# A change to a kernel

A Trainium2 kernel in Tile. Each change is traced through the code before it is run; then its result is given, and at the end why.

## The inputs

From the reference program:

~~~python
D_MODEL = 1024
BATCH = 1
SEQ = 512
DEPTH = 2
N_MIXERS = 2
N_S5_LAYERS = (DEPTH + 1) // 2
N_ATTN_LAYERS = DEPTH // 2
S5_GROUP = 16
S5_GROUPS = D_MODEL // S5_GROUP
S5_STATE = 64
S5_DT_MIN = 1e-3
S5_DT_MAX = 1e-1
S5_EIG_CLIP = -1e-4
ATTN_HEAD_DIM = 64
ATTN_HEADS = D_MODEL // (2 * ATTN_HEAD_DIM)
Q_BLOCK = 128
REL_BUCKETS = 32
REL_MAX_DIST = 128
D_FF = 2816
CONV_WIDTH = 3
NORM_EPS = 1e-6
SUBLN_EPS = 1e-5
kernel_name = "hybrid_s5_diffattn_convffn_encoder"
_drawn_inputs = setup_inputs
def setup_inputs(seed: int = 0) -> dict:
    key = jax.random.key(seed)
    ks = jax.random.split(key, 32)
    nA, nB = N_S5_LAYERS, N_ATTN_LAYERS
    G, P, C = S5_GROUPS, S5_STATE, S5_GROUP
    D, F, dh = D_MODEL, D_FF, ATTN_HEAD_DIM
    nrm = jax.random.normal
    f32 = jnp.float32
    lam_im_base = jnp.pi * jnp.arange(P, dtype=f32)
    return {
        "x": nrm(ks[0], (BATCH, SEQ, D), f32),
        "rel_bias": 0.5 * nrm(ks[1], (REL_BUCKETS, ATTN_HEADS), f32),
        "norm_mix_g": 1.0 + 0.02 * nrm(ks[2], (DEPTH, D), f32),
        "norm_ffn_g": 1.0 + 0.02 * nrm(ks[3], (DEPTH, D), f32),
        "final_norm_g": 1.0 + 0.02 * nrm(ks[4], (D,), f32),
        "s5_lambda_re": -0.5 + 0.01 * nrm(ks[5], (nA, 2, G, P), f32),
        "s5_lambda_im": lam_im_base + 0.01 * nrm(ks[6], (nA, 2, G, P), f32),
        "s5_log_step": jax.random.uniform(ks[7], (nA, 2, G), f32,
                                          minval=math.log(S5_DT_MIN), maxval=math.log(S5_DT_MAX)),
        "s5_b_re": nrm(ks[8], (nA, 2, G, P, C), f32) * (0.5 / C) ** 0.5,
        "s5_b_im": nrm(ks[9], (nA, 2, G, P, C), f32) * (0.5 / C) ** 0.5,
        "s5_c_re": nrm(ks[10], (nA, 2, G, C, P), f32) * (0.5 / P) ** 0.5,
        "s5_c_im": nrm(ks[11], (nA, 2, G, C, P), f32) * (0.5 / P) ** 0.5,
        "s5_d": nrm(ks[12], (nA, D), f32),
        "s5_glu_w": nrm(ks[13], (nA, D, D), f32) * D ** -0.5,
        "s5_glu_b": 0.01 * nrm(ks[14], (nA, D), f32),
        "attn_w_qkv": nrm(ks[15], (nB, D, 3 * D), f32) * D ** -0.5,
        "attn_lambda_q1": 0.1 * nrm(ks[16], (nB, dh), f32),
        "attn_lambda_k1": 0.1 * nrm(ks[17], (nB, dh), f32),
        "attn_lambda_q2": 0.1 * nrm(ks[18], (nB, dh), f32),
        "attn_lambda_k2": 0.1 * nrm(ks[19], (nB, dh), f32),
        "attn_subln_g": 1.0 + 0.02 * nrm(ks[20], (nB, 2 * dh), f32),
        "attn_w_o": nrm(ks[21], (nB, D, D), f32) * D ** -0.5,
        "ffn_w_up": nrm(ks[22], (DEPTH, D, 2 * F), f32) * D ** -0.5,
        "ffn_conv_w": nrm(ks[23], (DEPTH, CONV_WIDTH, 2 * F), f32) * CONV_WIDTH ** -0.5,
        "ffn_conv_b": 0.01 * nrm(ks[24], (DEPTH, 2 * F), f32),
        "ffn_w_down": nrm(ks[25], (DEPTH, F, D), f32) * F ** -0.5,
    }
def setup_inputs(seed=0):
    import zlib
    import numpy as np
    out = dict(_drawn_inputs(seed))
    spreads = {}
    factors = {'norm_ffn_g': 2.976,
     'final_norm_g': 24.284,
     's5_lambda_re': 200.0,
     's5_glu_b': 8.0,
     'attn_subln_g': 84.306,
     'ffn_conv_b': 4.931,
     's5_lambda_im': 24.32,
     's5_log_step': 25.515,
     's5_b_re': 33.728,
     's5_b_im': 33.56,
     's5_c_re': 33.704,
     's5_c_im': 33.4}
    for name, (base, spread) in spreads.items():
        noise = np.random.default_rng([zlib.crc32(name.encode()), seed]).standard_normal(out[name].shape)
        drawn = base * np.exp(spread * noise) if base else spread * noise
        out[name] = __import__('jax').numpy.asarray(drawn.astype(out[name].dtype))
    for name, factor in factors.items():
        out[name] = (out[name] * factor).astype(out[name].dtype)
    return out
~~~

## The kernel

This version passes the check below. Parts that the changes do not touch are left out, as marked.

~~~python
import math
from contextlib import ExitStack
import numpy as np
import concourse.bass as bass
import concourse.tile as tile
from concourse import mybir
from concourse._compat import with_exitstack
F32 = mybir.dt.float32
F32R = mybir.dt.float32r
I32 = mybir.dt.int32
AF = mybir.ActivationFunctionType
ALU = mybir.AluOpType
AX = mybir.AxisListType
PSUM = bass.MemoryType.PSUM
D = 1024
T = 512
NF = 22
LAMBDA_INIT = 0.8 - 0.6 * math.exp(-0.3 * 1)
# ... lines 19 to 27 left out
C_GLUB, C_MIX1, C_FFN0, C_FFN1, C_FIN, C_CW, C_CB, C_SUB = 0, 8, 16, 24, 32, 40, 304, 392
# ... lines 29 to 31 left out
def trunk(ctx, tc, xs, xt, sp, bx, cx, sv, vec, lamv, biasw, wglu, wup, wdn, wv, wqk, wo, out):
    nc = tc.nc
    V, S, G, PE, SY = nc.vector, nc.scalar, nc.gpsimd, nc.tensor, nc.sync
    def pool(name, bufs, side=None, space=None):
        kw = dict(name=name, bufs=bufs, reuse_waits="tile")
        if side:
            kw["side"] = side
        if space:
            kw["space"] = space
        return tc.alloc_tile_pool(**kw)
    ctx.enter_context(tc.manual_schedule())
    const = pool("const", 1, "left")
    hup = pool("hup", 1, "left")
    ap_ = pool("arena", 4, "left")
    def arena(dt, shape, name):
        return ap_.tile(shape, dt, tag="A", name=name)
    u = hup.tile([128, 64, 64], F32, tag="hu", name="u")
    s5c = pool("s5c", 1, "left")
    spt = s5c.tile([128, 3, 64], F32, name="spt")
    sct = s5c.tile([128, 192], F32, name="sct")
# ... lines 52 to 58 stand in the diff
    cpool = pool("cpool", 1, "right")
    cxt = cpool.tile([128, 2, 2048 + 16], F32, name="cxt")
    PR = cpool.tile([128, 8, 128], F32, name="PR")
    PI = cpool.tile([128, 8, 128], F32, name="PI")
    vs = pool("vs", 1, "right")
    bxt = arena(F32, [128, 2, 2048], "bxt")
    SY.dma_start(out=spt, in_=sp)
    SY.dma_start(out=svt, in_=sv)
    for i in range(4):
        SY.dma_start(out=u[:, 16 * i:16 * i + 16], in_=xs[:, 1024 * i:1024 * i + 1024])
# ... lines 69 to 75 stand in the diff
    bd = svt[:, 96:224]
    ident = svt[:, 224:352]
    ones = const.tile([128, 1], F32, name="ones")
    V.memset(ones, 1.0)
    units = [(wglu[i], 2048) for i in range(4)]
    def ffn_units(l):
        us = [(wup[l, j], 2048) for j in range(12)]
        us += [(wdn[l, m], 1408) for m in range(8)]
        us += [(wup[l, j], 2048) for j in range(12, 22)]
        us += [(wdn[l, 8 + m], 1408) for m in range(8)]
# ... lines 86 to 96 stand in the diff
            self.raw, self.hl, self.nd, self.ns, self.cur = {}, {}, 0, 0, -1
        def dma(self):
            i = self.nd
            if i < len(units):
                src, n = units[i]
                r = self.rawp.tile([128, 2048], F32, tag="raw", name=f"raw{i}")
                SY.dma_start(out=r[:, 0:n], in_=src)
                self.raw[i] = r
                self.nd += 1
        def split(self, half):
            i = self.ns
            if i >= len(units):
                return
            n = units[i][1]
            if half == 0:
                self.hl[i] = (
                    self.whl.tile([128, 2048], F32R, tag="hi", name=f"hi{i}"),
                    self.whl.tile([128, 2048], F32R, tag="lo", name=f"lo{i}"),
                )
            h0, h1 = (0, n // 256 * 128) if half == 0 else (n // 256 * 128, n)
            hi, lo = self.hl[i]
            S.activation(hi[:, h0:h1], self.raw[i][:, h0:h1], AF.Copy)
            V.tensor_tensor(lo[:, h0:h1], self.raw[i][:, h0:h1], hi[:, h0:h1].bitcast(F32), op=ALU.subtract)
            if half == 1:
                del self.raw[i]
                self.ns += 1
        def start(self):
            self.cur += 1
            while self.nd < min(self.cur + 3, len(units)):
                self.dma()
            return self.hl.pop(self.cur)
    ws = WStream()
    def rsqrt(dst, src, tmp, iters=3):
        V.tensor_scalar(dst.bitcast(I32), src.bitcast(I32), -0.5, 1597463007.0, op0=ALU.mult, op1=ALU.add)
        for _ in range(iters):
            V.tensor_tensor(tmp, dst, dst, op=ALU.mult)
            V.scalar_tensor_tensor(tmp, tmp, -0.5, src, op0=ALU.mult, op1=ALU.mult)
            V.scalar_tensor_tensor(dst, tmp, 1.5, dst, op0=ALU.add, op1=ALU.mult)
    def chains(*gens):
        live = list(gens)
# ... lines 137 to 143 left out
    sq = arena(F32, [128, 4096], "sq")
    tsc = arena(F32, [128, 4096], "tsc")
# ... lines 146 to 153 left out
    for i in range(4):
        S.activation(sq[:, 1024 * i:1024 * i + 1024], uf[:, 1024 * i:1024 * i + 1024], AF.Square)
    for i in range(8):
        PE.matmul(ssp, lhsT=bd, rhs=sq[:, 512 * i:512 * i + 512], start=(i == 0), stop=(i == 7))
    def gain(g0, g1):
        for gi in range(g0, g1):
            S.activation(u[:, gi], u[:, gi], AF.Copy, scale=gnu[:, gi:gi + 1])
    lre, lim, lst = spt[:, 0], spt[:, 1], spt[:, 2]
    def vexp(dst, z):
# ... lines 163 to 165 left out
        V.tensor_scalar(n, z, LOG2E, MAGIC, op0=ALU.mult, op1=ALU.add)
        yield
        V.tensor_scalar(n, n, MAGIC, None, op0=ALU.subtract)
        yield
        V.scalar_tensor_tensor(r, n, -LN2_HI, z, op0=ALU.mult, op1=ALU.add)
        yield
        V.scalar_tensor_tensor(r, n, -LN2_LO, r, op0=ALU.mult, op1=ALU.add)
        yield
        V.tensor_scalar(p, r, EXP_C[7], None, op0=ALU.mult)
        yield
        for k in range(6, 0, -1):
            V.scalar_tensor_tensor(p, p, EXP_C[k], r, op0=ALU.add, op1=ALU.mult)
            yield
        V.tensor_scalar(r.bitcast(I32), n, 127.0, 8388608.0, op0=ALU.add, op1=ALU.mult)
        yield
        V.scalar_tensor_tensor(dst, p, 1.0, r, op0=ALU.add, op1=ALU.mult)
        yield
    step, mag, ang, nn, rr, sh, cs, sn, zz = (tmp() for _ in range(9))
    nr, den, q1, q2, q3, q4 = (tmp() for _ in range(6))
    def ch_den():
        V.tensor_scalar(lre, lre, -1e-4, None, op0=ALU.min)
        yield
        V.tensor_tensor(q1, lre, lre, op=ALU.mult)
        yield
        V.tensor_tensor(q2, lim, lim, op=ALU.mult)
        yield
        V.tensor_tensor(den, q1, q2, op=ALU.add)
# ... lines 193 to 195 left out
    def ch_ang():
        V.tensor_tensor(ang, step, lim, op=ALU.mult)
        yield
        V.tensor_scalar(nn, ang, 1.0 / (2 * math.pi), MAGIC, op0=ALU.mult, op1=ALU.add)
        yield
        V.tensor_scalar(nn, nn, MAGIC, None, op0=ALU.subtract)
        yield
        V.scalar_tensor_tensor(rr, nn, -TWO_PI_1, ang, op0=ALU.mult, op1=ALU.add)
        yield
        V.scalar_tensor_tensor(rr, nn, -TWO_PI_2, rr, op0=ALU.mult, op1=ALU.add)
        yield
        V.scalar_tensor_tensor(rr, nn, -TWO_PI_3, rr, op0=ALU.mult, op1=ALU.add)
        yield
        V.tensor_scalar(rr, rr, PI_CLAMP, -PI_CLAMP, op0=ALU.min, op1=ALU.max)
        S.activation(sh, rr, AF.Sin, scale=0.5)
        S.activation(sn, rr, AF.Sin)
# ... lines 212 to 215 left out
        V.tensor_tensor(cs, sh, sh, op=ALU.mult)
        yield
        V.tensor_scalar(cs, cs, -2.0, 1.0, op0=ALU.mult, op1=ALU.add)
        yield
    def ch_mag():
        V.tensor_tensor(zz, step, lre, op=ALU.mult)
# ... lines 222 to 233 left out
    def cmul(orr, oi, ar, ai, br, bi, n, alt=0):
# ... lines 235 to 237 left out
        V.tensor_tensor(v[0], ar, br, op=ALU.mult)
        yield
        V.tensor_tensor(v[1], ai, bi, op=ALU.mult)
        yield
        V.tensor_tensor(v[2], ar, bi, op=ALU.mult)
        yield
        V.tensor_tensor(v[3], ai, br, op=ALU.mult)
        yield
        V.tensor_tensor(orr, v[0], v[1], op=ALU.subtract)
        yield
        V.tensor_tensor(oi, v[2], v[3], op=ALU.add)
        yield
    def pk(k, n=1):
        if n == 1:
            return PRh[:, k], PIh[:, k]
        return [x[:, k:k + 1].to_broadcast([128, n, 64]) for x in (PRh, PIh)]
    def ch_f():
        V.tensor_scalar(nr, PRh[:, 1], -1.0, None, op0=ALU.add)
# ... lines 256 to 258 left out
        V.tensor_tensor(q1, nr, lre, op=ALU.mult)
# ... lines 260 to 262 left out
        V.tensor_tensor(q2, nr, lim, op=ALU.mult)
        yield
        V.tensor_tensor(q1, q1, q3, op=ALU.add)
        yield
        V.tensor_tensor(q4, q4, q2, op=ALU.subtract)
# ... lines 268 to 280 left out
    def ftab(g4):
        f = F[g4] = ps1.tile([128, 2, 2, 8, 16], F32, tag="F", name="F", bufs=2)
        for dr in range(2):
            for ti, tab in enumerate((FRh, FIh)):
                src = tab[64 * dr:64 * dr + 64, :, g4 * 16:g4 * 16 + 16]
                if dr == 0:
                    src = src[:, ::-1]
                for ri in range(2):
                    dst = f[64 * ri:64 * ri + 64, dr, ti]
                    sg = 1.0 if ri + ti == 0 else -1.0
                    if g4 == 0 and dr == 1:
                        V.tensor_scalar(dst, src, sg, None, op0=ALU.mult)
                    else:
                        S.mul(dst, src, sg)
# ... lines 295 to 298 left out
    def tok():
        ss, ms, rt = tmp(), tmp(), tmp()
        V.tensor_reduce(ss, ssp.rearrange("p (g j) -> p j g", j=64), axis=AX.X, op=ALU.add)
        V.tensor_scalar(ms, ss, 1.0 / D, 1e-6, op0=ALU.mult, op1=ALU.add)
        rsqrt(rst, ms, rt)
    def unorm(c):
        ub = u[:, 8 * c:8 * c + 8]
        G.tensor_tensor(ub, ub, rst.unsqueeze(1).to_broadcast([128, 8, 64]), op=ALU.mult)
    ddg = vs.tile([128, 16, 16], F32, name="ddg")
    G.tensor_tensor(
        ddg, dq.unsqueeze(2).to_broadcast([128, 16, 16]), dmask.unsqueeze(1).to_broadcast([128, 16, 16]), op=ALU.mult
# ... lines 310 to 314 left out
    def bc(x, d0):
        return x[:, d0:d0 + 8].unsqueeze(2).to_broadcast([128, 8, 8, 16])
    def kbc(tab):
        return tab.rearrange("p k d -> p d k").unsqueeze(3).to_broadcast([128, 8, 8, 16])
# ... lines 319 to 322 left out
    def wbuild():
        for b4 in range(4):
            wt = arena(F32, [128, 2, 16, 8, 16], f"W{b4}")
            W.append(wt)
            for hf in range(2):
                for dr in range(2):
                    d0 = dr * 64 + (2 * b4 + hf) * 8
                    dst = wt[:, dr, hf * 8:hf * 8 + 8]
# ... lines 331 to 334 left out
                    G.tensor_tensor(dst, bc(X1, d0), kbc(a1), op=ALU.mult)
                    G.tensor_tensor(w2, bc(X2, d0), kbc(a2), op=ALU.mult)
                    G.tensor_tensor(dst, dst, w2, op=ALU.add)
                    yield
    wgen = wbuild()
    def in_mm(b, vts):
        p2, dr = divmod(b, 2)
        ips = ps1.tile([128, 4, 2, 64], F32, tag="ips", name="ips", bufs=1)
        for pl in range(4):
            for e in range(2):
                i = 2 * pl + e
                for ri in range(2):
                    PE.matmul(
# ... lines 348 to 353 left out
        S.copy(IZ[:, :, dr, :, p2 * 4:p2 * 4 + 4], ips.rearrange("p r i j -> p j i r"))
    def kt(p2, kq):
        ktp = ps1.tile([128, 2, 2, 128], F32, tag="k", name="ktp", bufs=2)
        for dr in range(2):
            for q in range(2):
                PE.transpose(ktp[:, dr, q], kq[:, dr, q], ident)
        for dr, kk in ((0, KF), (1, KB)):
            S.copy(
# ... lines 362 to 366 left out
    for b in range(18):
        p2, dr = divmod(b, 2)
        if b < 16:
            d0 = dr * 64 + p2 * 8
            f = F[p2 // 2]
            fl = (p2 % 2) * 8
            vb = vs.tile([128, 8, 8, 16], F32, tag="vb", name="vb", bufs=3)
            vb2 = ps1.tile([128, 8, 8, 16], F32, tag="vb2", name="vb2", bufs=1)
            V.tensor_tensor(vb, bc(Xb, d0), kbc(f[:, dr, 0, :, fl:fl + 8]), op=ALU.mult)
            V.tensor_tensor(vb2, bc(Yb, d0), kbc(f[:, dr, 1, :, fl:fl + 8]), op=ALU.mult)
            V.tensor_tensor(vb, vb, vb2, op=ALU.add)
            vtt[b] = []
        for q in range(2):
            if b < 16:
                vtp = ps1.tile([128, 4, 128], F32, tag="vtp", name="vtp", bufs=1)
                for i in range(4):
                    PE.transpose(vtp[:, i], vb[:, q * 4 + i].rearrange("p k c -> p (k c)"), ident)
                vt = vs.tile([128, 4, 128], F32, tag="vt", name="vt", bufs=4)
                S.copy(vt, vtp)
                vtt[b].append(vt)
            if q == 0 and 0 < b < 16:
                in_mm(b - 1, vtt.pop(b - 1))
        if b == 15:
            in_mm(15, vtt.pop(15))
        if b < 16:
            if dr == 0:
                kps = ps1.tile([128, 2, 2, 128], F32, tag="k", name="kps", bufs=2)
            for q in range(2):
                for i in range(4):
                    dg = d0 + q * 4 + i
                    PE.matmul(
# ... lines 398 to 404 left out
            if dr == 1:
                kq = vs.tile([128, 2, 2, 128], F32, tag="kq", name="kq", bufs=2)
                S.copy(kq, kps)
# ... lines 408 to 415 left out
            for _ in range(4):
                next(fgen, None)
        if b % 2 == 0 and b >= 2:
            kq = kqs[b // 2 - 1]
            V.tensor_tensor(kq[:, 0, :, 112:128], kq[:, 0, :, 112:128], kq[:, 1, :, 0:16], op=ALU.add)
            V.tensor_tensor(kq[:, 0, :, 112:128], kq[:, 0, :, 112:128], ddg[:, b - 2:b], op=ALU.add)
        if b % 2 == 1 and b >= 3:
            kt(b // 2 - 1, kqs.pop(b // 2 - 1))
        if b == 1:
            chains(cmul(*pk(3), *pk(1), *pk(2), 1), cmul(*pk(5), *pk(1), *pk(4), 1, alt=1))
            chains(cmul(PRh[:, 6:9], PIh[:, 6:9], PRh[:, 2:5], PIh[:, 2:5], *pk(4, 3), 3))
            for dr in range(2):
                for ri in range(2):
                    for tab, src in ((PR, PRh), (PI, PIh)):
                        G.tensor_scalar(tab[64 * ri:64 * ri + 64, :, 64 * dr:64 * dr + 64], src[64 * dr:64 * dr + 64, 1:9],
                                        -1.0 if tab is PI and ri == 0 else 1.0, None, op0=ALU.mult)
            for e in range(2):
                for dr in range(2):
                    rows = slice(64 * dr, 64 * dr + 64)
                    av, iv = (x[rows, 8].rearrange("p (r e) -> p r e", e=2)[:, :, e] for x in (PRh, PIh))
                    for c0, src, sg in ((32 * dr, av, 1.0), (64 + 64 * dr, iv, 1.0), (96 + 64 * dr, iv, -1.0)):
                        G.tensor_scalar(sct[64 * e:64 * e + 64, c0:c0 + 32], src, sg, None, op0=ALU.mult)
    for _ in wgen:
# ... lines 439 to 443 left out
    for t in range(8):
        SY.dma_start(out=TT[0:16 * (t + 1), t], in_=KF[16 * (7 - t):128])
        if t < 7:
            SY.dma_start(out=TT[16 * (t + 1):128, t], in_=KB[16:16 * (8 - t)])
# ... lines 448 to 450 left out
    S.copy(scp[:, 0:192], sct)
# ... lines 452 to 454 left out
    def intra(bk):
        yp = ps2.tile([128, 4, 8, 16], F32, tag="yp", name="yp", bufs=5)
        yb[bk] = yp
        for pl in range(4):
            for e in range(2):
                gi = (bk * 4 + pl) * 2 + e
                PE.matmul(yp[64 * e:64 * e + 64, pl], lhsT=u[:, gi], rhs=TT[:, :, gi], start=(pl == 0), stop=False,
# ... lines 462 to 464 left out
    for bk in range(NB, 8):
        intra(bk)
        S.copy(ys[bk - NB], yb.pop(bk))
# ... lines 468 to 472 left out
    def out_half(bk, half, dr):
        yp = yb[bk]
        j0 = 32 * half
        for pl in range(4):
            pr = bk * 4 + pl
            for e in range(2):
                gl = (pr % 8) * 2 + e
                r0 = 64 * e + j0
                PE.matmul(yp[r0:r0 + 32, pl], lhsT=IZ[:, j0:j0 + 32, dr, e, pr], rhs=W[pr // 8][:, dr, gl],
                          start=False, stop=True, skip_group_check=True, tile_position=(0, r0))
    for s in range(64):
        sl = s % 8
        cur = St[:, sl]
        if s < 63:
# ... lines 487 to 492 left out
            for dr in range(2):
                V.tensor_tensor(acc[dr], cur[:, dr], ARt[:, dr].unsqueeze(1).to_broadcast([128, 2, 32]), op=ALU.mult)
                V.tensor_tensor(scr0[:, dr], cur[:, dr, ::-1], AIt[:, dr], op=ALU.mult)
            for dr in range(2):
                V.tensor_tensor(acc[dr], acc[dr], scr0[:, dr], op=ALU.add)
            for dr in range(2):
                j = s if dr == 0 else 63 - s
                V.tensor_tensor(nx[:, dr], acc[dr], IZ[:, j, dr], op=ALU.add)
        if sl == 7:
            b8 = s - 7
            for dr in range(2):
                for e in range(2):
                    for ri in range(2):
                        src = St[64 * e:64 * e + 64, :, dr, ri]
                        if dr == 0:
                            dst = IZ[64 * ri:64 * ri + 64, b8:b8 + 8, dr, e]
                        else:
                            dst = IZ[64 * ri:64 * ri + 64, 56 - b8:64 - b8, dr, e]
                            src = src[:, ::-1]
                        S.copy(dst, src)
# ... lines 513 to 518 left out
    ws.rawp = pool("raw", 2, "right")
    ws.whl = pool("whl", 2, "right")
    ws.dma()
    ws.dma()
# ... lines 523 to 528 left out
    def out_fin(bk):
        if bk >= NB:
            yb[bk] = ps2.tile([128, 4, 8, 16], F32, tag="yp", name="yp", bufs=5)
            for pl in range(4):
                pr = bk * 4 + pl
                for dr in range(2):
                    for e in range(2):
                        PE.matmul(yb[bk][64 * e:64 * e + 64, pl], lhsT=IZ[:, :, dr, e, pr],
# ... lines 537 to 545 left out
        src = yb.pop(bk).rearrange("p r t c -> p t r c")
        if bk >= NB:
            V.tensor_tensor(dst, src, ys[bk - NB].rearrange("p r t c -> p t r c"), op=ALU.add)
        elif bk % 2 == 0:
            S.copy(dst, src)
        else:
            V.tensor_copy(dst, src)
    def gelu(blk):
        Y = Yt.pop(blk)
        if blk % 2 == 0:
            gx[blk // 2] = arena(F32R, [128, 4, 2, 512], f"gx{blk}")
        for e in range(2):
            tr = ps2.tile([128, 64, 8], F32, tag="yp", name="tr", bufs=5)
            for t in range(8):
                PE.transpose(tr[:, :, t], Y[64 * e:64 * e + 64, t].rearrange("p r c -> p (r c)"),
                             ident[64 * e:64 * e + 64, 64 * e:64 * e + 64])
            gt = syp.tile([128, 512], F32, tag="yy", name="gt")
            S.activation(gt, tr.rearrange("p j t -> p (j t)"), AF.Gelu_apprx_tanh)
            ghi, glo = ghl(e * 4 + blk)
            S.activation(ghi, gt, AF.Copy)
            V.tensor_tensor(glo, gt, ghi.bitcast(F32), op=ALU.subtract)
    for blk in range(4):
# ... lines 568 to 571 left out
        if blk == 1:
            ws.split(0)
            ws.split(1)
    gelu(3)
    h = hup.tile([128, 8, 512], F32, tag="hu", name="h")
    for i in range(2):
        SY.dma_start(out=h[:, 4 * i:4 * i + 4], in_=xt[:, 2048 * i:2048 * i + 2048].rearrange("p (m t) -> p m t", t=512))
# ... lines 579 to 584 left out
    xhi = xnp.tile([128, 8, 512], F32R, name="xhi")
    xlo = xnp.tile([128, 8, 512], F32R, name="xlo")
    psd = [None]
    def mm3(ps, wh, wl, xh, xl, first, last):
        PE.matmul(ps, lhsT=wh, rhs=xh, start=first, stop=False)
        PE.matmul(ps, lhsT=wh, rhs=xl, start=False, stop=False)
        PE.matmul(ps, lhsT=wl, rhs=xh, start=False, stop=last)
    ssum = [None]
    def norm_part(m, gcol, first, split=True):
        sqt = wk.tile([128, 512], F32, tag="sqt", name="sqt", bufs=1)
        S.activation(sqt, h[:, m], AF.Square)
        if first:
            ssum[0] = wk.tile([128, 512], F32, tag="ssum", name="ssum", bufs=1)
            G.tensor_copy(ssum[0], sqt)
        else:
            G.tensor_tensor(ssum[0], ssum[0], sqt, op=ALU.add)
        if split:
# ... lines 602 to 623 stand in the diff
    for un in range(4):
        wh, wl = ws.start()
        for ml in range(2):
            m = 2 * un + ml
            ws.split(ml)
            ps = psd[0].tile([128, 512], F32, tag="mm", name="ps", bufs=6)
            for ki, k in enumerate(korder):
                ghi, glo = ghl(k)
                o = (ml * 8 + k) * 128
                mm3(ps, wh[:, o:o + 128], wl[:, o:o + 128], ghi, glo, ki == 0, ki == 7)
            th = gl.tile([128, 512], F32, tag="th", name="th", bufs=2)
            S.activation(th, ps, AF.Tanh, bias=hb[:, m:m + 1], scale=0.5)
            ghi, glo = ghl(m)
            gs = gl.tile([128, 512], F32, tag="gs", name="gs", bufs=2)
            G.tensor_tensor(gs, ghi.bitcast(F32), glo.bitcast(F32), op=ALU.add)
            V.scalar_tensor_tensor(th, th, 1.0, gs, op0=ALU.add, op1=ALU.mult)
            V.scalar_tensor_tensor(h[:, m], th, 0.5, h[:, m], op0=ALU.mult, op1=ALU.add)
            norm_part(m, C_FFN0, m == 0)
    if DBG:
        SY.dma_start(out=DBG["h1"], in_=h.rearrange("p m t -> p (m t)"))
    gl.release()
    def ffn(l, next_gcol, split_next, hook):
        fp = pool(f"ffn{l}", 1, "left")
        tpb = [fp.tile([128, 514], F32, name=f"tpb{i}") for i in range(4)]
        for t in tpb:
            G.memset(t[:, 0:514:513], 0.0)
        _, rb = None, None
        acts = {}
        state = {"rb": None, "slot": None, "nt": 0}
# ... lines 653 to 666 stand in the diff
                cw = [vect[:, C_CW + (l * 3 + i) * 44 + c:C_CW + (l * 3 + i) * 44 + c + 1] for i in range(3)]
                cb = vect[:, C_CB + l * 44 + c:C_CB + l * 44 + c + 1]
                V.tensor_tensor(tb[:, 1:513], ps, state["rb"], op=ALU.mult)
                acc = fp.tile([128, 512], F32, tag="acc", name="acc", bufs=4)
                S.activation(acc, tb[:, 1:513], AF.Identity, bias=cb, scale=cw[1])
# ... lines 672 to 677 stand in the diff
            S.activation(accs[0], accs[0], AF.Silu)
            V.tensor_tensor(accs[0], accs[0], accs[1], op=ALU.mult)
            S.activation(sl[:, j % 4, 0], accs[0], AF.Copy)
            V.tensor_tensor(sl[:, j % 4, 1], accs[0], sl[:, j % 4, 0].bitcast(F32), op=ALU.subtract)
            acts[j] = (sl[:, j % 4, 0], sl[:, j % 4, 1])
        def down(hf):
            for m in range(8):
                wh, wl = ws.start()
                ws.split(0)
                ws.split(1)
                ps = psd[0].tile([128, 512], F32, tag="mm", name="ps", bufs=6)
                for k in range(11):
                    ah, al = acts[hf * 11 + k]
                    mm3(ps, wh[:, k * 128:k * 128 + 128], wl[:, k * 128:k * 128 + 128], ah, al, k == 0, k == 10)
                V.tensor_tensor(h[:, m], ps, h[:, m], op=ALU.add)
                if hf == 1:
                    norm_part(m, next_gcol, m == 0, split_next)
        for j in range(12):
            up(j)
        down(0)
        for j in range(12, 22):
            up(j)
        down(1)
        fp.release()
    ffn(0, C_MIX1, True, None)
    psd[0].release()
    if DBG:
# ... lines 705 to 725 stand in the diff
            ws.split(1)
            for kl in range(2):
                k = un * 2 + kl
                for q in range(4):
                    xh, xl = xhi[:, k, 128 * q:128 * q + 128], xlo[:, k, 128 * q:128 * q + 128]
                    wk_h, wk_l = wh[:, kl * 512:kl * 512 + 512], wl[:, kl * 512:kl * 512 + 512]
# ... lines 732 to 741 stand in the diff
            V.scalar_tensor_tensor(lo, vps[q], rtk[:, q:q + 1], hi.bitcast(F32), op0=ALU.mult, op1=ALU.subtract)
    qk = {}
    def proj(hd, which):
        st = {}
        def part(k0):
# ... lines 747 to 757 stand in the diff
                        k == 0, k == 7)
                if k0 == 6:
                    tq = at.tile([128, 512], F32, tag="tq", name="tq", bufs=1)
                    V.scalar_tensor_tensor(tq, st["ps"], 0.125 if which == 0 else 1.0, rbt, op0=ALU.mult, op1=ALU.mult)
                    t = qk[hd]
                    S.activation(t[:, 2 * which], tq, AF.Copy)
                    V.tensor_tensor(t[:, 2 * which + 1], tq, t[:, 2 * which].bitcast(F32), op=ALU.subtract)
# ... lines 765 to 876 stand in the diff
    psd[0].release()
    psd[0] = pool("ps5", 1, space=PSUM)
    ffn(1, C_FIN, False, None)
# ... lines 880 to 886 stand in the diff
        (SY if m % 2 == 0 else S).dma_start(out=out[:, 512 * m:512 * m + 512], in_=y)
    psd[0].release()
    fin.release()
    wk.release()
    xnp.release()
    ws.whl.release()
    ws.rawp.release()
    ap_.release()
    hup.release()
    const.release()
def _buckets():
    rel = np.arange(-511, 512)
    n = np.abs(rel)
    nf = np.maximum(n, 1).astype(np.float32)
    large = 8 + (np.log(nf / np.float32(8)) / np.float32(math.log(128 / 8)) * np.float32(8)).astype(np.int32)
    large = np.minimum(large, 15)
    return np.where(rel > 0, 16, 0) + np.where(n < 8, n, large)
def _layout(i):
# ... lines 905 to 908 left out
    r["xs"] = f(x.reshape(64, 8, 2, 32, 16).transpose(1, 4, 3, 2, 0).reshape(128, 4096))
    r["xt"] = f(x.T.reshape(8, 128, 512).transpose(1, 0, 2).reshape(128, 4096))
    def dgp(v):
        return v.reshape(2, 2, 32, 64).transpose(0, 3, 2, 1).reshape(128, 64)
    ls = np.broadcast_to(a["s5_log_step"][0][:, :, None], (2, 64, 64))
    r["sp"] = f(np.stack([dgp(a["s5_lambda_re"][0]), dgp(a["s5_lambda_im"][0]), dgp(ls)], 1))
    def bl(v):
        return v.reshape(2, 2, 32, 64, 16).transpose(3, 0, 2, 1, 4).reshape(64, 2048)
    def cl(v):
        return v.reshape(2, 2, 32, 16, 64).transpose(4, 0, 2, 1, 3).reshape(64, 2048)
# ... lines 919 to 926 left out
    gn = a["norm_mix_g"][0].reshape(2, 32, 16).transpose(2, 1, 0).reshape(16, 64)
    sv[:, 0:64] = np.tile(gn, (8, 1))
    dd = a["s5_d"][0].reshape(2, 16, 2, 16)
    dqv = np.zeros((2, 2, 32, 16), np.float32)
    dqv[:, :, :16, :] = dd.transpose(2, 0, 3, 1)
    sv[:, 64:80] = dqv.reshape(128, 16)
# ... lines 933 to 937 left out
    def cols(v):
        return v.reshape(-1, 128).T
# ... lines 940 to 942 left out
    vec[:, C_FFN1:C_FFN1 + 8] = cols(a["norm_ffn_g"][1])
    vec[:, C_FIN:C_FIN + 8] = cols(a["final_norm_g"])
    vec[:, C_CW:C_CW + 264] = cols(a["ffn_conv_w"])
    vec[:, C_CB:C_CB + 88] = cols(a["ffn_conv_b"])
    vec[:, C_SUB] = a["attn_subln_g"][0]
    r["vec"] = vec
    lam = np.stack([a["attn_lambda_q1"][0], a["attn_lambda_k1"][0], a["attn_lambda_q2"][0], a["attn_lambda_k2"][0]])
    r["lamv"] = f(np.broadcast_to(lam[None], (128, 4, 64)))
    tbl = a["rel_bias"][_buckets()]
    idx = np.clip(np.arange(896)[None] - 384 - np.arange(128)[:, None] + 511, 0, 1022)
    r["biasw"] = f(tbl[idx].transpose(2, 0, 1))
    w = a["s5_glu_w"][0].reshape(8, 128, 4, 2, 128)
    r["wglu"] = f(w.transpose(2, 1, 3, 0, 4).reshape(4, 128, 2048))
    w = a["ffn_w_up"].reshape(2, 8, 128, 2, NF, 128)
    r["wup"] = f(w.transpose(0, 4, 2, 3, 1, 5).reshape(2, NF, 128, 2048))
    w = a["ffn_w_down"].reshape(2, 2, 11, 128, 8, 128)
    r["wdn"] = f(w.transpose(0, 1, 4, 3, 2, 5).reshape(2, 16, 128, 1408))
    qkv = a["attn_w_qkv"][0]
    w = qkv[:, 2048:].reshape(4, 2, 128, 2, 512)
    r["wv"] = f(w.transpose(3, 0, 2, 1, 4).reshape(8, 128, 1024))
    w = qkv[:, :2048].reshape(8, 128, 2, 8, 128)
    r["wqk"] = f(w.transpose(3, 2, 1, 0, 4).reshape(8, 2, 128, 1024))
    w = a["attn_w_o"][0].reshape(2, 4, 128, 4, 2, 128)
    r["wo"] = f(w.transpose(0, 3, 2, 4, 1, 5).reshape(8, 128, 1024))
    return r
_ORDER = ["xs", "xt", "sp", "bx", "cx", "sv", "vec", "lamv", "biasw", "wglu", "wup", "wdn", "wv", "wqk", "wo"]
def kernel(**inputs):
    import concourse.bacc as _bacc
    from concourse.bass_utils import run_bass_kernel_spmd as _run
    arrays = _layout(inputs)
    nc = _bacc.Bacc("TRN2", target_bir_lowering=False, num_devices=1)
    args = [nc.dram_tensor(n, arrays[n].shape, F32, kind="ExternalInput").ap() for n in _ORDER]
    o = nc.dram_tensor("out", (128, 4096), F32, kind="ExternalOutput").ap()
    with tile.TileContext(nc) as tc:
        trunk(tc, *args, o)
    r = _run(nc, [arrays], core_ids=[0])
    y = np.asarray(r.results[0]["out"])
    return np.ascontiguousarray(y.reshape(128, 8, 512).transpose(2, 1, 0).reshape(1, T, D))
~~~

## The check

Each version is built for the chip and then run in the instruction-level simulator with its race detector on. The run must end, and the outputs must be finite and agree with the reference within bounds. A version can fail by a data race, a semaphore race, a deadlock, NaN or inf, wrong values, a read of memory that it has not written, or a refusal by the build. The simulator fills memory that was never written with NaN and refuses most reads of bytes that still belong to an earlier tile. Tile gives a tile its slot at its first write; tiles of one tag take their slots in the order in which the code first writes them, while other ready work may be reordered; a deadlock over slots is found when the kernel is built.

## Change 1, to the kernel above

~~~diff
--- before.py
+++ after.py
@@ -52,7 +52,6 @@
     scr0 = s5c.tile([128, 2, 2, 32], F32, name="scr0")
     svt = const.tile([128, 64 + 16 + 16 + 128 + 128], F32, name="svt")
     vect = const.tile([128, NVEC], F32, name="vect")
-    lamt = const.tile([128, 4, 64], F32, name="lamt")
     izp = pool("iz", 1, "left")
     IZ = izp.tile([128, 64, 2, 2, 32], F32, name="IZ")
     syp = pool("syp", 4, "left")
@@ -69,7 +68,6 @@
     SY.dma_start(out=bxt, in_=bx)
     SY.dma_start(out=cxt, in_=cx)
     SY.dma_start(out=vect, in_=vec)
-    SY.dma_start(out=lamt, in_=lamv)
     gnu = svt[:, 0:64]
     dq = svt[:, 64:80]
     dmask = svt[:, 80:96]
@@ -86,11 +84,8 @@
         return us
     units += ffn_units(0)
     units += [(wv[i], 1024) for i in range(8)]
-    for h in range(8):
-        units += [(wqk[h, 0], 1024), (wqk[h, 1], 1024)]
-        if h in (6, 7):
-            units += [(wo[h - 6], 1024)]
-    units += [(wo[2 + i], 1024) for i in range(6)]
+    units += [(wqk[h // 2, h % 2], 1024) for h in range(16)]
+    units += [(wo[i], 1024) for i in range(8)]
     units += ffn_units(1)
     class WStream:
         def __init__(self):
@@ -602,22 +597,37 @@
             gc = vect[:, gcol + m:gcol + m + 1]
             S.activation(xhi[:, m], h[:, m], AF.Copy, scale=gc)
             V.scalar_tensor_tensor(xlo[:, m], h[:, m], gc, xhi[:, m].bitcast(F32), op0=ALU.mult, op1=ALU.subtract)
-    def tok_rstd(src, n, eps):
+    def rstd_stat(src, n, eps):
         st = psd[0].tile([128, 512], F32, tag="aux", name="st", bufs=1)
         for q in range(4):
             PE.matmul(st[:, q:q + 1], lhsT=src[:, 128 * q:128 * q + 128], rhs=ones, start=True, stop=True)
         t3 = wk.tile([128, 3, 4], F32, tag="t3", name="t3", bufs=2)
         V.tensor_scalar(t3[:, 0], st[:, 0:4], 1.0 / n, eps, op0=ALU.mult, op1=ALU.add)
         rsqrt(t3[:, 1], t3[:, 0], t3[:, 2])
+        return t3[:, 1]
+    def rstd_bcast(rt, n):
         rp = psd[0].tile([128, 512], F32, tag="aux", name="rp", bufs=1)
         for q in range(4):
-            PE.matmul(rp[:, 128 * q:128 * q + 128], lhsT=t3[:, 1, q:q + 1].to_broadcast([128, 128]), rhs=ident,
+            PE.matmul(rp[:, 128 * q:128 * q + 128], lhsT=rt[:, q:q + 1].to_broadcast([128, 128]), rhs=ident,
                       start=True, stop=True)
         rb = wk.tile([128, 512], F32, tag=f"rb{n}", name="rb", bufs=1)
         S.copy(rb, rp)
-        return t3[:, 1], rb
+        return rb
     psd[0] = pool("ps3", 1, space=PSUM)
     gl = pool("glu", 1, "left")
+    lamt = gl.tile([128, 4, 64], F32, name="lamt")
+    S.dma_start(out=lamt, in_=lamv)
+    lt = gl.tile([128, 2, 64], F32, name="lt")
+    lsum = gl.tile([128, 4], F32, name="lsum")
+    for i in range(2):
+        V.tensor_tensor(lt[:, i], lamt[:, 2 * i], lamt[:, 2 * i + 1], op=ALU.mult)
+        V.tensor_reduce(lsum[:, i:i + 1], lt[:, i], axis=AX.X, op=ALU.add)
+    S.activation(lsum[:, 2:4], lsum[:, 0:2], AF.Exp)
+    nlam = const.tile([128, 1], F32, name="nlam")
+    V.tensor_tensor(nlam, lsum[:, 3:4], lsum[:, 2:3], op=ALU.subtract)
+    V.tensor_scalar(nlam, nlam, -LAMBDA_INIT, None, op0=ALU.add)
+    gsub = const.tile([128, 1], F32, name="gsub")
+    V.tensor_scalar(gsub, vect[:, C_SUB:C_SUB + 1], 1.0 - LAMBDA_INIT, None, op0=ALU.mult)
     hb = gl.tile([128, 8], F32, name="hb")
     V.tensor_scalar(hb, vect[:, C_GLUB:C_GLUB + 8], 0.5, None, op0=ALU.mult)
     korder = [0, 4, 1, 5, 2, 6, 3, 7]
@@ -653,14 +663,7 @@
         def up(j):
             wh, wl = ws.start()
             accs = []
-            for gv in range(2):
-                ws.split(gv)
-                ps = psd[0].tile([128, 512], F32, tag="mm", name="ps", bufs=6)
-                for k in range(8):
-                    o = (gv * 8 + k) * 128
-                    mm3(ps, wh[:, o:o + 128], wl[:, o:o + 128], xhi[:, k], xlo[:, k], k == 0, k == 7)
-                    if j == 0 and gv == 0 and k == 7:
-                        _, state["rb"] = tok_rstd(ssum[0], D, 1e-6)
+            def evac(gv, ps):
                 tb = tpb[state["nt"] % 4]
                 state["nt"] += 1
                 c = gv * NF + j
@@ -672,6 +675,22 @@
                 V.scalar_tensor_tensor(acc, tb[:, 0:512], cw[0], acc, op0=ALU.mult, op1=ALU.add)
                 V.scalar_tensor_tensor(acc, tb[:, 2:514], cw[2], acc, op0=ALU.mult, op1=ALU.add)
                 accs.append(acc)
+            for gv in range(2):
+                ws.split(gv)
+                ps = psd[0].tile([128, 512], F32, tag="mm", name="ps", bufs=6)
+                for k in range(8):
+                    o = (gv * 8 + k) * 128
+                    mm3(ps, wh[:, o:o + 128], wl[:, o:o + 128], xhi[:, k], xlo[:, k], k == 0, k == 7)
+                    if j == 0 and gv == 1 and k == 0:
+                        rt = rstd_stat(ssum[0], D, 1e-6)
+                    if j == 0 and gv == 1 and k == 6:
+                        state["rb"] = rstd_bcast(rt, D)
+                if j == 0 and gv == 0:
+                    ps0 = ps
+                    continue
+                if j == 0:
+                    evac(0, ps0)
+                evac(gv, ps)
             if j % 4 == 0:
                 state["slot"] = arena(F32R, [128, 4, 2, 512], f"act{l}_{j}")
             sl = state["slot"]
@@ -705,21 +724,11 @@
         SY.dma_start(out=DBG["h2"], in_=h.rearrange("p m t -> p (m t)"))
     at = pool("attn", 1, "left")
     psd[0] = pool("ps4", 1, space=PSUM)
-    lt = const.tile([128, 2, 64], F32, name="lt")
-    lsum = const.tile([128, 4], F32, name="lsum")
-    for i in range(2):
-        V.tensor_tensor(lt[:, i], lamt[:, 2 * i], lamt[:, 2 * i + 1], op=ALU.mult)
-        V.tensor_reduce(lsum[:, i:i + 1], lt[:, i], axis=AX.X, op=ALU.add)
-    S.activation(lsum[:, 2:4], lsum[:, 0:2], AF.Exp)
-    nlam = const.tile([128, 1], F32, name="nlam")
-    V.tensor_tensor(nlam, lsum[:, 3:4], lsum[:, 2:3], op=ALU.subtract)
-    V.tensor_scalar(nlam, nlam, -LAMBDA_INIT, None, op0=ALU.add)
-    gsub = const.tile([128, 1], F32, name="gsub")
-    V.tensor_scalar(gsub, vect[:, C_SUB:C_SUB + 1], 1.0 - LAMBDA_INIT, None, op0=ALU.mult)
+    def bank(tag, name):
+        return psd[0].tile([128, 512], F32, tag=tag, name=name, bufs={"sc": 2, "tr": 2, "pj": 2, "pv": 1, "aux": 1}[tag])
     vsl = [arena(F32R, [128, 4, 2, 512], f"v{i}") for i in range(2)]
-    rtok = rbt = None
     for eh in range(2):
-        vps = [psd[0].tile([128, 512], F32, tag="mm", name="ps", bufs=6) for _ in range(4)]
+        vps = [bank(t, "vps") for t in (("sc", "sc", "tr", "tr"), ("pj", "pj", "pv", "sc"))[eh]]
         for un in range(4):
             wh, wl = ws.start()
             ws.split(0)
@@ -732,10 +741,12 @@
                     PE.matmul(vps[q], lhsT=xh, rhs=wk_h, start=(k == 0), stop=False)
                     PE.matmul(vps[q], lhsT=xh, rhs=wk_l, start=False, stop=False)
                     PE.matmul(vps[q], lhsT=xl, rhs=wk_h, start=False, stop=(k == 7))
-            if eh == 0 and un == 0:
-                rtok, rbt = tok_rstd(ssum[0], D, 1e-6)
+            if eh == 0 and un == 1:
+                rtok = rstd_stat(ssum[0], D, 1e-6)
                 rtk = const.tile([128, 4], F32, name="rtk")
                 V.tensor_copy(rtk, rtok)
+            if eh == 0 and un == 2:
+                rbt = rstd_bcast(rtk, D)
         for q in range(4):
             hi, lo = vsl[eh][:, q, 0], vsl[eh][:, q, 1]
             S.activation(hi, vps[q], AF.Copy, scale=rtk[:, q:q + 1])
@@ -747,11 +758,11 @@
             def f():
                 if k0 == 0:
                     st["w"] = ws.start()
-                    ws.split(0)
-                    ws.split(1)
-                    st["ps"] = psd[0].tile([128, 512], F32, tag="mm", name="ps", bufs=6)
+                    st["ps"] = bank("pj", "pj")
                     if which == 0:
                         qk[hd] = at.tile([128, 4, 512], F32R, tag="qk", name="qkt", bufs=2)
+                if k0 < 4:
+                    ws.split(k0 // 2)
                 wh, wl = st["w"]
                 for k in range(k0, k0 + 2):
                     mm3(st["ps"], wh[:, k * 128:k * 128 + 128], wl[:, k * 128:k * 128 + 128], xhi[:, k], xlo[:, k],
@@ -765,112 +776,156 @@
             return f
         return [part(k0) for k0 in (0, 2, 4, 6)]
     ot = {}
-    def oproj(hf, un):
-        st = {}
-        def part(ml):
-            def f():
-                if ml == 0:
-                    st["w"] = ws.start()
-                    ws.split(0)
-                    ws.split(1)
-                m = un * 2 + ml
-                wh, wl = st["w"]
-                ps = psd[0].tile([128, 512], F32, tag="mm", name="ps", bufs=6)
-                for k in range(4):
-                    o = (ml * 4 + k) * 128
-                    mm3(ps, wh[:, o:o + 128], wl[:, o:o + 128], ot[hf][:, k, 0], ot[hf][:, k, 1], k == 0, k == 3)
-                V.tensor_tensor(h[:, m], ps, h[:, m], op=ALU.add)
-                if hf == 1:
-                    norm_part(m, C_FFN1, m == 0)
-            return f
-        return [part(0), part(1)]
-    def scores(hd, q, bias):
+    wop = {}
+    def owt(hf, m):
+        un = 4 * hf + m // 2
+        if un not in wop:
+            wop[un] = ws.start()
+            ws.split(0)
+            ws.split(1)
+        return wop[un]
+    def osum(hf, m, ps, ks):
+        wh, wl = owt(hf, m)
+        for k in ks:
+            o = ((m % 2) * 4 + k) * 128
+            mm3(ps, wh[:, o:o + 128], wl[:, o:o + 128], ot[hf][:, k, 0], ot[hf][:, k, 1], k == 0, k == 3)
+    def oadd(hf, m, ps, first=False):
+        V.tensor_tensor(h[:, m], ps, h[:, m], op=ALU.add)
+        if hf == 1:
+            norm_part(m, C_FFN1, first)
+    def ofull(hf, m):
+        def f():
+            ps = bank("pj", "po")
+            osum(hf, m, ps, range(4))
+            oadd(hf, m, ps)
+        return f
+    sc, mxs, pds, biases = {}, {}, {}, {}
+    def load_bias(hd):
+        biases[hd] = at.tile([128, 896], F32, tag="bias", name="bias", bufs=2)
+        SY.dma_start(out=biases[hd], in_=biasw[hd])
+    def scores(i):
+        hd, q = divmod(i, 4)
         t = qk[hd]
-        sc = []
-        mx = at.tile([128, 8], F32, tag="mx", name="mx", bufs=4)
+        mx = mxs[i] = at.tile([128, 8], F32, tag="mx", name="mx", bufs=4)
+        pss = [bank("sc", "sc") for _ in range(2)]
+        for n, (a, b) in enumerate(((0, 2), (0, 3), (1, 2))):
+            for c in range(2):
+                r = slice(64 * c, 64 * c + 64)
+                PE.matmul(pss[c], lhsT=t[r, a, 128 * q:128 * q + 128], rhs=t[r, b], start=(n == 0), stop=(n == 2))
+        sc[i] = []
         for c in range(2):
-            r = slice(64 * c, 64 * c + 64)
-            ps = psd[0].tile([128, 512], F32, tag="mm", name="ps", bufs=6)
-            qh, ql = t[r, 0, 128 * q:128 * q + 128], t[r, 1, 128 * q:128 * q + 128]
-            PE.matmul(ps, lhsT=qh, rhs=t[r, 2], start=True, stop=False)
-            PE.matmul(ps, lhsT=qh, rhs=t[r, 3], start=False, stop=False)
-            PE.matmul(ps, lhsT=ql, rhs=t[r, 2], start=False, stop=True)
-            s = at.tile([128, 512], F32, tag="s", name="s", bufs=4)
-            V.tensor_tensor_reduce(s, ps, bias[:, 384 - 128 * q:896 - 128 * q], op0=ALU.add, op1=ALU.max, scale=1.0,
-                                   scalar=-3.0e38, accum_out=mx[:, c:c + 1])
-            sc.append(s)
+            s = at.tile([128, 512], F32, tag=f"s{c}", name="s", bufs=3 - c)
+            V.tensor_tensor_reduce(s, pss[c], biases[hd][:, 384 - 128 * q:896 - 128 * q], op0=ALU.add, op1=ALU.max,
+                                   scale=1.0, scalar=-3.0e38, accum_out=mx[:, c:c + 1])
+            sc[i].append(s)
         V.tensor_scalar(mx[:, 2:4], mx[:, 0:2], -1.0, None, op0=ALU.mult)
         for c in range(2):
-            S.activation(sc[c], sc[c], AF.Exp, bias=mx[:, 2 + c:3 + c], accum_out=mx[:, 4 + c:5 + c])
+            S.activation(sc[i][c], sc[i][c], AF.Exp, bias=mx[:, 2 + c:3 + c], accum_out=mx[:, 4 + c:5 + c])
+    def norm1(i):
+        mx = mxs[i]
         V.reciprocal(mx[:, 6:8], mx[:, 4:6])
         V.tensor_tensor(mx[:, 7:8], mx[:, 7:8], nlam, op=ALU.mult)
-        G.tensor_scalar(sc[1], sc[1], mx[:, 7:8], None, op0=ALU.mult)
-        pd = at.tile([128, 512], F32, tag="pd", name="pd", bufs=2)
-        V.scalar_tensor_tensor(pd, sc[0], mx[:, 6:7], sc[1], op0=ALU.mult, op1=ALU.add)
-        return pd
-    def transp(pd, q, pt):
-        ps = psd[0].tile([128, 4, 128], F32, tag="mm", name="ptp", bufs=6)
+        G.tensor_scalar(sc[i][1], sc[i][1], mx[:, 7:8], None, op0=ALU.mult)
+    def norm2(i):
+        s0, s1 = sc.pop(i)
+        V.scalar_tensor_tensor(s0, s0, mxs.pop(i)[:, 6:7], s1, op0=ALU.mult, op1=ALU.add)
+        pds[i] = s0
+    ptt = arena(F32R, [128, 4, 2, 512], "pt")
+    def transp(i):
+        pd = pds.pop(i)
+        q = i % 4
+        ps = bank("tr", "ptp").rearrange("p (k t) -> p k t", t=128)
         for kt in range(4):
             PE.transpose(ps[:, kt], pd[:, 128 * kt:128 * kt + 128], ident)
-        hi, lo = pt[:, :, 0, 128 * q:128 * q + 128], pt[:, :, 1, 128 * q:128 * q + 128]
+        hi, lo = ptt[:, :, 0, 128 * q:128 * q + 128], ptt[:, :, 1, 128 * q:128 * q + 128]
         S.activation(hi, ps, AF.Copy)
-        V.tensor_tensor(lo, ps, hi.bitcast(F32), op=ALU.subtract)
-    def pv(hd, pt):
-        ps = psd[0].tile([128, 512], F32, tag="pv", name="pvp", bufs=1)
+        return lambda: V.tensor_tensor(lo, ps, hi.bitcast(F32), op=ALU.subtract)
+    pvs = {}
+    def pv(hd):
+        ps = bank("pv", "pvp")
         for kt in range(4):
             c0 = 128 * (hd % 4)
             vh, vl = (vsl[hd // 4][:, kt, i, c0:c0 + 128] for i in range(2))
-            mm3(ps, vh, vl, pt[:, kt, 0], pt[:, kt, 1], kt == 0, kt == 3)
+            mm3(ps, vh, vl, ptt[:, kt, 0], ptt[:, kt, 1], kt == 0, kt == 3)
         sqt = wk.tile([128, 512], F32, tag="sqt", name="sqt", bufs=1)
         S.activation(sqt, ps, AF.Square)
-        return ps, sqt
-    def subln(hd, ps, sqt):
-        _, rb = tok_rstd(sqt, 128, 1e-5)
+        pvs[hd] = (ps, sqt)
+    def sub1(hd):
+        pvs[hd] += (rstd_stat(pvs[hd][1], 128, 1e-5),)
+    def sub2(hd):
+        ps, _, rt = pvs.pop(hd)
+        rb = rstd_bcast(rt, 128)
         tq = at.tile([128, 512], F32, tag="tq", name="tq", bufs=1)
         V.scalar_tensor_tensor(tq, ps, gsub, rb, op0=ALU.mult, op1=ALU.mult)
+        if hd % 4 == 0:
+            ot[hd // 4] = arena(F32R, [128, 4, 2, 512], f"o{hd}")
         o = ot[hd // 4]
         S.activation(o[:, hd % 4, 0], tq, AF.Copy)
         V.tensor_tensor(o[:, hd % 4, 1], tq, o[:, hd % 4, 0].bitcast(F32), op=ALU.subtract)
+    load_bias(0)
+    load_bias(1)
     for f in proj(0, 0) + proj(0, 1):
         f()
-    for hd in range(8):
-        fill = []
-        if hd < 7:
-            fill += proj(hd + 1, 0) + proj(hd + 1, 1)
-        if hd in (5, 6):
-            fill += oproj(0, hd - 5)
-        if hd == 7:
-            fill += oproj(0, 2) + oproj(0, 3)
-        fill = fill[::-1]
-        def fl(n=1):
-            for _ in range(n):
-                if fill:
-                    fill.pop()()
-        bias = at.tile([128, 896], F32, tag="bias", name="bias", bufs=1)
-        S.dma_start(out=bias, in_=biasw[hd])
-        if hd % 4 == 0:
-            ot[hd // 4] = arena(F32R, [128, 4, 2, 512], f"o{hd}")
-        pt = arena(F32R, [128, 4, 2, 512], f"pt{hd}")
-        pds = [None] * 4
-        pds[0] = scores(hd, 0, bias)
-        fl(2)
-        pds[1] = scores(hd, 1, bias)
-        fl(2)
-        transp(pds[0], 0, pt)
-        pds[2] = scores(hd, 2, bias)
-        fl(2)
-        transp(pds[1], 1, pt)
-        pds[3] = scores(hd, 3, bias)
-        fl(2)
-        transp(pds[2], 2, pt)
-        fl(1)
-        transp(pds[3], 3, pt)
-        fl(10)
-        ps, sqt = pv(hd, pt)
-        subln(hd, ps, sqt)
-    for un in range(4):
-        for f in oproj(1, un):
-            f()
+    fill = []
+    for hd in range(1, 8):
+        fill += proj(hd, 0) + proj(hd, 1)
+    fill += [ofull(0, m) for m in range(8)]
+    fill = fill[::-1]
+    def fl(n=1):
+        for _ in range(n):
+            if fill:
+                fill.pop()()
+    fl(2)
+    for i in range(32):
+        hd, q = divmod(i, 4)
+        if q == 0 and 0 < hd < 7:
+            load_bias(hd + 1)
+        scores(i)
+        if i >= 6 and i % 4 == 2:
+            pv((i - 6) // 4)
+        lo = transp(i - 2) if i >= 2 else None
+        if i >= 1:
+            norm1(i - 1)
+        if lo:
+            lo()
+        fl()
+        if i >= 1:
+            norm2(i - 1)
+        if i >= 6 and i % 4 == 3:
+            sub1((i - 7) // 4)
+        fl()
+        if i >= 8 and i % 4 == 0:
+            sub2((i - 8) // 4)
+    sub2(6)
+    lo = transp(30)
+    norm1(31)
+    lo()
+    norm2(31)
+    fl(8)
+    pp = {}
+    for m in range(2):
+        pp[m] = bank("sc", "po")
+        osum(1, m, pp[m], range(3))
+    lo = transp(31)
+    lo()
+    for m in range(2, 4):
+        pp[m] = bank("pj", "po")
+        osum(1, m, pp[m], range(3))
+    pv(7)
+    m = 4
+    pp[m] = bank("tr", "po")
+    osum(1, m, pp[m], range(3))
+    sub1(7)
+    m = 5
+    pp[m] = bank("tr", "po")
+    osum(1, m, pp[m], range(3))
+    sub2(7)
+    for n, m in enumerate(range(8)):
+        if m not in pp:
+            pp[m] = bank("pj", "po")
+            osum(1, m, pp[m], range(3))
+        osum(1, m, pp[m], [3])
+        oadd(1, m, pp[m], n == 0)
     if DBG:
         SY.dma_start(out=DBG["h3"], in_=h.rearrange("p m t -> p (m t)"))
     at.release()
@@ -880,7 +935,7 @@
     if DBG:
         SY.dma_start(out=DBG["h4"], in_=h.rearrange("p m t -> p (m t)"))
     fin = pool("fin", 1, "left")
-    _, rb = tok_rstd(ssum[0], D, 1e-6)
+    rb = rstd_bcast(rstd_stat(ssum[0], D, 1e-6), D)
     for m in range(8):
         y = fin.tile([128, 512], F32, tag="y", name="y", bufs=4)
         V.scalar_tensor_tensor(y, h[:, m], vect[:, C_FIN + m:C_FIN + m + 1], rb, op0=ALU.mult, op1=ALU.mult)
~~~

### Trace

1. The diff, in order:
   - `lamt` leaves `const`, and its SY load goes.
   - `units`: all 16 `wqk` first, then `wo[0..7]`.
   - `tok_rstd` splits into `rstd_stat` and `rstd_bcast` (PSUM tag `aux`, `t3` bufs 2).
   - `lamt`, `lt`, `lsum` move to pool `glu`; `nlam`, `gsub` are computed there into `const`.
   - `up`: evacuation becomes `evac`; for `j == 0` both matmul groups precede it.
   - Attention PSUM: tag `mm` becomes `sc` 2, `tr` 2, `pj` 2, beside `pv` 1 and `aux` 1 as before.
   - `proj` spreads its splits over parts 0 and 2.
   - `oproj` becomes `owt`/`osum`/`oadd`/`ofull`, with `wop` keeping weights.
   - `scores`, `norm1`, `norm2`, `transp`, `pv`, `sub1`, `sub2` are pipelined over 32 steps with one `ptt`; the tail sums heads 4-6 before head 7.
   - The final norm uses the two new helpers.

2. Lambda block. `S.dma_start(out=lamt, in_=lamv)` writes before `V.tensor_tensor(lt[:, i], ...)` reads. `lsum[:, 0:2]` is written by the two reduces, `2:4` by Exp, and `nlam` reads `3:4` and `2:3`. All operands are SBUF. `gl.release()` follows the last use, and results that live on are in `const`. `glu` gains about what `const` loses. Closed.

3. `up(0)`. Trip gv=0 fills bank `ps0` and continues. In gv=1, `rstd_stat` comes at k=0 and `rstd_bcast` at k=6, so `state["rb"]` exists before `evac(0, ps0)` reads it. `evac` takes `gv` as a parameter, so `c = gv * NF + j` is 0 and then 22. `accs` keeps its order. The statistics use the separate bank `aux`, so an open group in `mm` is not cleared. Closed by `evac(0, ps0)` following the loop's k=6.

4. Attention banks: 2+2+2+1+1 = 8, and PSUM has 8. For eh=0 `vps` takes sc, sc, tr, tr; for eh=1 pj, pj, pv, sc. The third `sc` waits for eh=0's evacuation, which stands earlier in the code. `rtk` is copied at un=1, and `rbt` made at un=2; the first `proj` read comes after both. Closed.

5. Does the fill keep up with `scores`? There are 56 proj parts and 8 `ofull`, 64 in all. `fl(2)` runs 0 and 1; step i runs 2i+2 and 2i+3. Head hd ends at index 8hd-1, at i=4hd-2, before `scores(4hd)`. `ofull(0,0)` is index 56, at i=27; `ot[0]` is complete after `sub2(3)` at i=20. The `qk` tile of hd+1 is first written at index 8hd+3, in step 4hd, after the last `scores` of hd-1 (step 4hd-1). With two slots this closes.

6. Softmax buffers. `s0` of step i is read last by `transp(i)` in step i+2; `scores(i+3)` needs that slot, and bufs is 3. `s1` ends at `norm2(i)` in step i+1, bufs 2, next used at i+2. `mx` has 4. `load_bias(hd+1)` at q=0 takes the slot of hd-1, already read. Closed.

7. `ptt` and `pv`. At i=4hd+6 `pv(hd)` is written before `transp(4hd+4)` overwrites column block 0; `transp(4hd+3)` came one step before. Single bank `pv`: `sub2(hd)` at 4hd+8 frees it before `pv(hd+1)` at 4hd+10. Arena: v0, v1, pt, o0 fill four slots; o4 at i=24 takes v0's, last read by `pv(3)` at i=18. Closed.

8. Weight stream during `proj`. `ws.start()` for unit c requests raw up to c+2; `split` then writes unit c+1 into the `hi`/`lo` slot of c-1. Pools: `ws.whl = pool("whl", 2, "right")`, so two `hi` and two `lo` tiles. Part k0=0 does `split(0)`, k0=2 does `split(1)`; unit c-1's last matmul is in the previous part 6. Closed by `if k0 < 4: ws.split(k0 // 2)`.

9. Weight stream in the output projection. Unit numbers: 4 wglu, 38 of ffn(0) (to 41), 8 wv (42-49), 16 wqk (50-65), wo 66-73. For hf=0, `ofull(0, m)` uses 66-69 with each unit finished before the next starts. Fine.

10. The tail with hf=1. Is an old unit still needed when its slot is rewritten?
   - m=0: `owt(1,0)` starts wo[4] = unit 70 and splits unit 71 into the slots of 69, which is finished. `osum(1, 0, pp[0], range(3))` reads 70; m=1 does too.
   - m=2: `owt(1,2)` starts unit 71, then `ws.split(0); ws.split(1)` splits unit 72. Its `hi72`, `lo72` need the slots of `hi70`, `lo70`.
   - The last loop, `osum(1, m, pp[m], [3])`, for m=0 and 1 takes `wop[4]`, which is unit 70 again, columns `((m % 2) * 4 + 3) * 128`.
   
   So unit 70's last reads stand after the write that needs its slots. Three units (70, 71, 72) must be live, with two slots.

11. Could this still drain? The kernel enters `tc.manual_schedule()`, so the tail is taken in the written order. On ScalarE, `S.activation(hi72...)` waits for unit 70's release. Behind it stands `pv(7)`'s `S.activation(sqt, ps, AF.Square)`. The Trainium skill's PSUM page states that ScalarE's queue is strict FIFO, so Square cannot pass. `sub1(7)` and `sub2(7)` need `sqt`; `sub2(7)` writes `ot[1][:, 3]`, which `osum(1, 0, pp[0], [3])` reads. That matmul is one of those whose end releases unit 70. The ring is closed.

12. A second ring runs through PE. `osum(1, 4, pp[4], range(3))` reads `hi72` and stands before `osum(1, 0, ..., [3])`; the skill's TensorE page says matmuls start and complete in program order. If the scheduler were free to move all ready work past the blocked split, head 7's chain could finish first; the manual schedule speaks against that freedom. Unit 73 into 71's slots repeats the pattern at m=4.

13. Other places in the tail. `pp[0]`, `pp[1]` in `sc`, `pp[2]`, `pp[3]` in `pj`, `pp[4]`, `pp[5]` in `tr` are separate open groups in separate banks; `aux` and `pv` remain for head 7. `pp[6]` takes a `pj` bank after `oadd(1, 2, ...)`. These close.

14. Forecast: steps 2-8 and 13 find no fault. Steps 10-11 find a wait cycle over the two `whl` slots, independent of data and met when the slots are assigned at build. The small doubt is how strictly the manual schedule holds the order. Deadlock is expected.

Verdict before the run: it deadlocks (chance of passing: 6 in 100).

### Result

The version deadlocked.

~~~text
DeadlockException: Deadlock detected!
Tile hi72_7274 (needed by I-7276, InstActivation from kernel.py::113) is waiting for a slot of tag 'hi' of pool 'whl' (bufs=2); all of that tag's slots are held by hi70_7136, hi71_7239.
Tile raw74_7315 (needed by I-7316, InstDMACopy from kernel.py::98) is waiting for a slot of tag 'raw' of pool 'raw' (bufs=2); all of that tag's slots are held by raw72_7237, raw73_7272.
If the tiles on a line above must be live at the same time, raise bufs= for their tag or give some of them another tag.
  line 1031, in kernel: with tile.TileContext(nc) as tc:
~~~

## Trying a fix

Step 10 found it: hi72 waits while hi70 and hi71 hold both whl slots, because unit 70's k=3 reads come later; raw74 is stuck behind that split. Repair: pack wo into four 2048-wide units, and delay the next split until the first tail unit ends.

~~~diff
--- before.py
+++ after.py
@@ -86,5 +86,5 @@
     units += [(wv[i], 1024) for i in range(8)]
     units += [(wqk[h // 2, h % 2], 1024) for h in range(16)]
-    units += [(wo[i], 1024) for i in range(8)]
+    units += [(wo[i], 2048) for i in range(4)]
     units += ffn_units(1)
     class WStream:
@@ -779,14 +779,15 @@
     wop = {}
     def owt(hf, m):
-        un = 4 * hf + m // 2
+        un = 2 * hf + m // 4
         if un not in wop:
             wop[un] = ws.start()
-            ws.split(0)
-            ws.split(1)
+            if un < 3:
+                ws.split(0)
+                ws.split(1)
         return wop[un]
     def osum(hf, m, ps, ks):
         wh, wl = owt(hf, m)
         for k in ks:
-            o = ((m % 2) * 4 + k) * 128
+            o = ((m % 4) * 4 + k) * 128
             mm3(ps, wh[:, o:o + 128], wl[:, o:o + 128], ot[hf][:, k, 0], ot[hf][:, k, 1], k == 0, k == 3)
     def oadd(hf, m, ps, first=False):
@@ -927,4 +928,7 @@
         osum(1, m, pp[m], [3])
         oadd(1, m, pp[m], n == 0)
+        if m == 3:
+            ws.split(0)
+            ws.split(1)
     if DBG:
         SY.dma_start(out=DBG["h3"], in_=h.rearrange("p m t -> p (m t)"))
@@ -1018,6 +1022,6 @@
     w = qkv[:, :2048].reshape(8, 128, 2, 8, 128)
     r["wqk"] = f(w.transpose(3, 2, 1, 0, 4).reshape(8, 2, 128, 1024))
-    w = a["attn_w_o"][0].reshape(2, 4, 128, 4, 2, 128)
-    r["wo"] = f(w.transpose(0, 3, 2, 4, 1, 5).reshape(8, 128, 1024))
+    w = a["attn_w_o"][0].reshape(2, 4, 128, 2, 4, 128)
+    r["wo"] = f(w.transpose(0, 3, 2, 4, 1, 5).reshape(4, 128, 2048))
     return r
 _ORDER = ["xs", "xt", "sp", "bx", "cx", "sv", "vec", "lamv", "biasw", "wglu", "wup", "wdn", "wv", "wqk", "wo"]
~~~

The tail now needs only units 68 and 69, one per whl slot. Unit 70, the first of ffn(1), is split after m=3 ends unit 68, and before ffn(1) starts it. No tile grows, since hi, lo and raw are already 2048 wide. The risks are the new column order, which the host layout and the offset in osum must share, and a later fault that the deadlock hid. The recount favours a pass. Chance of passing: 86 in 100.

The patched version passed the check.

The run confirms that two `whl` slots suffice with the four wider `wo` units and the later split; the patched version was not run on a chip. The patch cures the fault and keeps the early sums for m=0..5. Its `un < 3` skips the split of unit 70 that `owt(1, 4)` would otherwise make, and each half split of a `wo` unit now covers 1,024 columns instead of 512. No run tested the layout hunk alone. No other printed place needs the same mend.

## Why change 1 failed

A tile's slot is free only after its last read, so where the reads that stand behind a split cannot run before it, the weight tiles that they read, plus the one being split ahead, must fit in the tag's `bufs`. The message and the code's order give that rule. Before the change `oproj` ran the same splits, but summed k=0..3 at once and finished each unit before starting the next, which protected these lines.

On a chip. The build stops while the instructions are being ordered, so no program exists and nothing reaches a chip.

The trace in hindsight. The cause was reached: step 10 named the waiting tile and the unit whose late reads hold it. The deciding steps 10 and 11 hold on recount. Step 10's "Three units" counts the units at that split; step 12 adds unit 73, split at m=4. The trace did not foresee the message's `raw` line, a consequence. Step 11 took the written order from the name `manual_schedule()`, an inference about the builder; the deadlock answers the doubt in steps 12 and 14, since no reordering got the blocked split past. Step 12's second ring rests on the same slots, and the patched version removes it too.

To carry over. When a change defers the last part of several accumulations, list at each later prefetch every weight tile whose last read stands behind it, the current unit too, and compare that count, prefetched unit included, with the tag's `bufs`.
